# A change to a kernel

A Trainium2 kernel in Tile for eight cores. Each change is traced through the code before it is run; then its result is given, and at the end why.

## The inputs

From the reference program:

~~~python
D_MODEL = 2048
BATCH = 1
SEQ = 256
DEPTH = 1
GRID_W = 64
CTX_LEN = 256
N_MOD = 9
D_FF = 5504
A_HEADS = 8
A_HEAD_DIM = 128
A_DIM = A_HEADS * A_HEAD_DIM
A_CHUNK = 128
ROWS_PER_CHUNK = A_CHUNK // GRID_W
SSD_HEADS = 16
SSD_HEAD_DIM = 64
SSD_DIM = SSD_HEADS * SSD_HEAD_DIM
SSD_GROUPS = 2
SSD_HPG = SSD_HEADS // SSD_GROUPS
SSD_STATE = 128
SSD_CHUNK = 128
CONV_W = 5
XBC_DIM = SSD_DIM + 2 * SSD_GROUPS * SSD_STATE
MIX_DIM = A_DIM + SSD_DIM
IN_COLS = 2 * A_DIM + SSD_DIM + XBC_DIM + 2 * SSD_HEADS
EPS = 1e-6
kernel_name = 'hybrid_gmlp_ssd_macaron_prefix_block'
_first_inputs = setup_float32
_narrow_inputs = setup_float32
~~~

The reference program's inputs, by name, type and shape, before any split over the cores:

~~~text
x: bfloat16 [1, 256, 2048]
c: bfloat16 [1, 2048]
ctx: bfloat16 [1, 256, 2048]
c_ctx: bfloat16 [2048]
w_mod: bfloat16 [1, 2048, 18432]
b_mod: bfloat16 [1, 18432]
norm_ffn1: bfloat16 [1, 2048]
ffn1_w_gate: bfloat16 [1, 2048, 5504]
ffn1_w_up: bfloat16 [1, 2048, 5504]
ffn1_w_down: bfloat16 [1, 5504, 2048]
norm_mix: bfloat16 [1, 2048]
w_in: bfloat16 [1, 2048, 4640]
conv_w: bfloat16 [1, 5, 1536]
conv_b: bfloat16 [1, 1536]
dt_bias: bfloat16 [1, 2, 16]
a_log: bfloat16 [1, 2, 16]
d_skip: bfloat16 [1, 16]
ssd_norm_g: bfloat16 [1, 1024]
gmlp_norm_g: bfloat16 [1, 1024]
gmlp_norm_b: bfloat16 [1, 1024]
gmlp_w_s: bfloat16 [1, 8, 128, 128]
gmlp_b_s: bfloat16 [1, 8, 128]
w_out: bfloat16 [1, 2048, 2048]
norm_ffn2: bfloat16 [1, 2048]
ffn2_w_gate: bfloat16 [1, 2048, 5504]
ffn2_w_up: bfloat16 [1, 2048, 5504]
ffn2_w_down: bfloat16 [1, 5504, 2048]
norm_final: bfloat16 [2048]
~~~

## The kernel

This version passes the check below. Parts that the changes do not touch are left out, as marked.

~~~python
from contextlib import ExitStack
import concourse.bass as bass
import concourse.tile as tile
from concourse import mybir
BF = mybir.dt.bfloat16
U16 = mybir.dt.uint16
F32 = mybir.dt.float32
AF = mybir.ActivationFunctionType
OP = mybir.AluOpType
AX = mybir.AxisListType
ALL = ("core_a", "core_b", "hbm")
EPS = 1e-6
D = 2048
FF = 688
NSEM = 40
def input_shard_spec():
    return {
        "x": (None, None, ALL),
        "ctx": (None, None, ALL),
        "norm_ffn1": (None, ALL),
        "norm_mix": (None, ALL),
        "norm_ffn2": (None, ALL),
        "norm_final": (ALL,),
        "ffn1_w_gate": (None, None, ALL),
        "ffn1_w_up": (None, None, ALL),
        "ffn1_w_down": (None, ALL, None),
        "ffn2_w_gate": (None, None, ALL),
        "ffn2_w_up": (None, None, ALL),
        "ffn2_w_down": (None, None, ALL),
        "dt_bias": (None, None, ALL),
        "a_log": (None, None, ALL),
        "d_skip": (None, ALL),
        "ssd_norm_g": (None, ALL),
        "gmlp_norm_g": (None, ALL),
        "gmlp_norm_b": (None, ALL),
        "gmlp_w_s": (None, ALL, None, None),
        "gmlp_b_s": (None, ALL, None),
        "w_out": (None, None, ALL),
    }
def kernel(tc, ins, outs):
    nc = tc.nc
    with (
        tc.sbuf_pool(name="sb", bufs=1) as sb,
        tc.sbuf_pool(name="dn", bufs=1) as dn,
        tc.psum_pool(name="ps", bufs=1) as ps,
    ):
        with tc.manual_schedule(), ExitStack() as stack:
            _body(tc, nc, ins, outs[0], sb, ps, dn, stack)
def _body(tc, nc, ins, out, sb, ps, dn, stack):
    V, S, G, T, Y = nc.vector, nc.scalar, nc.gpsimd, nc.tensor, nc.sync
    def t(shape, dtype, name, **kw):
        return sb.tile(shape, dtype, name=name, **kw)
    doff = [0]
    def td(shape, dtype, name):
        n = 1
        for z in shape[1:]:
            n *= z
        n = (n * (2 if dtype == BF else 4) + 31) // 32 * 32
        o = doff[0]
        doff[0] += n
        assert doff[0] <= 24576, (name, doff[0])
        return dn.tile(shape, dtype, name=name, offset=o)
    def keep_warm(n, src, tag="tr"):
        pw = ps.tile([128, 256], F32, name="warm", tag=tag, bufs=2 if tag == "tr" else 4)
        for _ in range(n):
            T.matmul(pw[:], idb[:], src, start=True, stop=True)
    def pmm(shape=(128, 512), dtype=F32, name="mm"):
        return ps.tile(list(shape), dtype, name=name, tag="mm", bufs=4)
    def psm(shape, dtype=F32, name="sm"):
        return ps.tile(list(shape), dtype, name=name, tag="sm", bufs=2)
    def ptr(shape, dtype=BF, name="tr"):
        return ps.tile(list(shape), dtype, name=name, tag="tr", bufs=2)
    SS0 = [t([128, 8, 2], F32, f"SS0{w}") for w in range(2)]
    H = [t([128, 8, 516], BF, f"H{j}") for j in range(2)]
    RS = [[t([128, 8, 256 + 4 * h], BF, f"RS{h}{j}") for j in range(2)] for h in range(2)]
    XG = [[H[j][:, :, 258:514] for j in range(2)], [H[j][:, :, 0:256] for j in range(2)]]
    SSQ = [t([128, 8, 2], F32, f"SSQ{h}") for h in range(2)]
    SH3 = t([128, 8, 4], BF, "SH3")
    SH6 = t([128, 8, 4], BF, "SH6")
    CG = t([128, 8, 64], BF, "CG")
    VST = t([128, 8, 4], F32, "VST")
    SSG = t([128, 8, 2], F32, "SSG")
    SSQ2 = t([128, 8, 2], F32, "SSQ2")
    shared = [*SS0, *H, *RS[0], *RS[1], *SSQ, SH3, SH6, CG, VST, SSG, SSQ2]
    A2 = [H[0][:, :, 0:256], H[0][:, :, 258:514], H[1][:, :, 0:256], H[1][:, :, 258:514], RS[0][0][:], RS[0][1][:]]
    AO, SO = RS[0]
    BG = RS[0][1][:, :, 0:128]
    X2G = [RS[1][0][:, :, 0:256], RS[1][1][:, :, 0:256]]
    FIN = RS[1]
    cc = stack.enter_context(tc.collective(replica_groups=[list(range(8))], shared_outs=[z[:] for z in shared], sems=NSEM))
    chain = []
    def dep(a, b):
        tc.add_manual_dep(a.ins, b.ins.name, mybir.DependencyInfo(mybir.DependencyClass.Sync, mybir.DependencyReason.DATA), reason="order")
    def ld(out_, in_, after=None, lag=3):
        i = Y.dma_start(out=out_, in_=in_)
        if len(chain) >= lag:
            dep(i, chain[-lag])
        if after is not None:
            dep(i, after)
        chain.append(i)
        return i
    def ld3(dst, src, n, after=None):
        step = 16 // n
        for k in range(0, 16, step):
            ld(dst[:, k : k + step], src[:, k : k + step], after)
    stA = t([128, 8, 256], BF, "stA", tag="snd", bufs=2)
    stB = t([128, 8, 256], BF, "stB", tag="snd", bufs=2)
    xtok = stA[:, 0:4, :]
    crow = t([32, 128], BF, "crow")
    prow = t([64, 128], BF, "prow")
    V.memset(prow[:], 0.0)
    wrm = t([128, 16], F32, "wrm")
    V.memset(wrm[:], 0.0)
    S.dma_start(out=xtok[:, 0:2, :], in_=ins["x"][0].rearrange("(b p) d -> p b d", p=128))
    pid = Y.partition_id()
    G.dma_start(out=crow[0:16, :], in_=ins["c"][0].rearrange("(k p) -> k p", p=128))
    G.dma_start(out=crow[16:32, :], in_=ins["c_ctx"].rearrange("(k p) -> k p", p=128))
    S.activation(wrm[:], wrm[:], AF.Silu)
    gate1 = t([128, 16, FF], BF, "gate1", tag="gate")
    up1 = t([128, 16, FF], BF, "up1", tag="up")
    gv1 = ins["ffn1_w_gate"][0].rearrange("(kb p) n -> p kb n", p=128)
    alg = t([128, 4], BF, "alg")
    pidg = G.partition_id()
    pidv = V.partition_id()
    pidt = T.partition_id()
    quart = pidt % 4
    bm = ins["b_mod"][0].rearrange("(k n) -> k n", k=9)
    wmv = ins["w_mod"][0].rearrange("(kb p) n -> p kb n", p=128)
    def load_wmod(k, after=None, halves=None):
        if halves is not None:
            for q in range(2):
                ld(halves[q], wmv[:, 8 * q : 8 * q + 8, bass.ds(pid * 256 + k * 2048, 256)], after)
            return halves
        wm = sb.tile([128, 16, 256], BF, name=f"wm{k}", tag="wm", bufs=2)
        ld3(wm, wmv[:, :, bass.ds(pid * 256 + k * 2048, 256)], 2, after)
        return wm
    wm = {}
# ... lines 138 to 143 left out
    def load_w(wt, src, part=None, after=None):
        for a, b in ((0, 344), (344, FF)) if part is None else (((0, 344), (344, FF))[part],):
            ld3(wt[:, :, a:b], src[:, :, a:b], 4, after)
    idf = t([128, 128], F32, "idf")
    onf = t([128, 128], F32, "onf")
    LE = t([128, 128], F32, "LE")
    GE = t([128, 128], F32, "GE")
    LT = t([128, 128], F32, "LT")
    GT = t([128, 128], F32, "GT")
# ... lines 153 to 156 left out
    G.affine_select(out=idf[:], in_=idf[:], compare_op=OP.not_equal, fill=1.0, base=0, pattern=[[-1, 128]], channel_multiplier=1)
# ... lines 158 to 163 left out
    def late_params():
        for i, nme in ((1, "norm_mix"), (2, "norm_ffn2")):
            G.dma_start(out=prw2[2 * i : 2 * i + 2, :], in_=ins[nme][0].rearrange("(j p) -> j p", p=128))
        G.dma_start(out=prw2[6:7, :], in_=ins["ssd_norm_g"][:, :])
        G.dma_start(out=prw2[7:8, :], in_=ins["gmlp_norm_g"][:, :])
        G.dma_start(out=prw2[8:9, :], in_=ins["gmlp_norm_b"][:, :])
        grp = pidg // 4
        coff = [pidg * 128, grp * 128 + 1024, grp * 128 + 1280]
        for i in range(3):
            G.dma_start(out=prw2[10 + 6 * i : 15 + 6 * i, :], in_=ins["conv_w"][0][:, bass.ds(coff[i], 128)])
            G.dma_start(out=prw2[15 + 6 * i : 16 + 6 * i, :], in_=ins["conv_b"][:, bass.ds(coff[i], 128)])
        for h in range(2):
            G.dma_start(out=dsk[64 * h : 64 * h + 64, :], in_=ins["d_skip"][:, h : h + 1].partition_broadcast(64))
        G.dma_start(out=dtb[:], in_=ins["dt_bias"][0].rearrange("a b -> (a b)").partition_broadcast(128))
        G.dma_start(out=gfin[:], in_=ins["norm_final"][:].partition_broadcast(128))
        G.dma_start(out=wsr[:], in_=ins["gmlp_w_s"][0, 0])
        G.dma_start(out=bsr[:], in_=ins["gmlp_b_s"][0, 0].partition_broadcast(128))
# ... lines 181 to 189 left out
    if True:
        nsem = [0]
        def bcast(dst, src, pattern="R p f -> S p R f", a2a=False):
            sem = cc.sems[nsem[0]]
            nsem[0] += 1
            kw = {"rearrange": pattern} if a2a else {"repeat": pattern}
            inc = cc.remote_dma_broadcast_einops(dst, src, remote_sem=sem, **kw)
            cc.wait_inc(sem, inc, acquire=[dst])
        def rstd_cols(dst, src_sum, n, scale):
            G.tensor_scalar(dst, src_sum, scale, EPS, op0=OP.mult, op1=OP.add)
            G.tensor_tensor(out=dst, in0=dst, in1=mhalf[:, 0:n], op=OP.pow)
        ssq0 = t([128, 4], F32, "ssq0")
        junk = t([128, 256], F32, "junk")
        def stream_stats(w):
            for i in range(2 * w, 2 * w + 2):
                q_ = S.activation(junk[:], xtok[:, i, :], AF.Square, accum_out=ssq0[:, i : i + 1])
            bcast(SS0[w][:], ssq0[:, 2 * w : 2 * w + 2])
            return q_
        def stream_cols(w):
            p_ = ptr([128, 2, 256])
            for j in range(2):
                for i in range(2):
                    T.transpose(p_[:, j, i * 128 : i * 128 + 128], xtok[:, 2 * w + i, j * 128 : j * 128 + 128], idb[:])
            V.tensor_copy(xT[:, :, 256 * w : 256 * w + 256], p_[:])
        ssq_done = stream_stats(0)
        for j in range(2):
            G.dma_start(out=prow[9 * j : 9 * j + 9, :], in_=bm[:, bass.ds(pidg * 256 + j * 128, 128)])
        wm[0] = load_wmod(0, ssq_done)
        ld3(gate1[:, :, 0:256], gv1[:, :, 0:256], 2)
        xT = t([128, 2, 512], BF, "xT")
        xnT = stB[:, 0:4, :].rearrange("p (j a) b -> p j (a b)", j=2)
        xn = stA[:, 4:8, :]
# ... lines 222 to 228 left out
        def early_columns():
            p_ = ptr([128, 64])
            T.transpose(p_[:], prow[:], idb[0:64, 0:64])
            V.tensor_copy(pcol[:, 0:20], p_[:, 0:20])
        bmc = pcol[:, 0:18].rearrange("p (j k) -> p k j", j=2)
        modc = t([128, 9, 2, 2], F32, "modc")
        def mod_done(k, pm):
            V.tensor_tensor(out=modc[:, k], in0=pm[:], in1=bmc[:, k, :].unsqueeze(2).to_broadcast([128, 2, 2]), op=OP.add)
        def mod_cols(k, mid=None, new=None, late=False, between=None):
            pm = (new or psm)([128, 2, 2])
            for j in range(2):
                if j and between is not None:
                    between()
                for kb in range(16):
                    w_ = wm[k][kb // 8][:, kb % 8, :] if isinstance(wm[k], list) else wm[k][:, kb, :]
                    T.matmul(pm[:, j, :], w_[:, j * 128 : j * 128 + 128], cT[:, kb, :], start=kb == 0, stop=kb == 15)
            if mid is not None:
# ... lines 246 to 250 left out
        def scale_cols(i, k):
            V.tensor_scalar(Ac[:, i], modc[:, k], 1.0, None, op0=OP.add)
            g = pcol[:, 18 + 2 * i : 20 + 2 * i]
            V.tensor_tensor(out=Ac[:, i], in0=Ac[:, i], in1=g.unsqueeze(2).to_broadcast([128, 2, 2]), op=OP.mult)
        rc0 = t([128, 4], F32, "rc0")
        def normalise(w):
            rs0 = t([128, 2], F32, "rs0", bufs=2)
            V.tensor_reduce(out=rs0[:], in_=SS0[w][:].rearrange("p r f -> p f r"), axis=AX.X, op=OP.add)
            rstd_cols(rc0[:, 2 * w : 2 * w + 2], rs0[:], 2, 1.0 / D)
            for i in range(2 * w, 2 * w + 2):
                V.tensor_scalar(xn[:, i, :], xtok[:, i, :], rc0[:, i : i + 1], None, op0=OP.mult)
            p_ = ptr([128, 2, 256])
            for j in range(2):
                for i in range(2):
                    T.transpose(p_[:, j, i * 128 : i * 128 + 128], xn[:, 2 * w + i, j * 128 : j * 128 + 128], idb[:])
            return p_
        px = normalise(0)
        mod_cols(1, early_columns)
        scale_cols(0, 1)
        pm0 = [pmm([128, 2]) for _ in range(2)]
        for q in range(2):
            for j in range(2):
                for kb in range(8 * q, 8 * q + 8):
                    T.matmul(pm0[j][:], wm[0][:, kb, j * 128 : j * 128 + 128], cT[:, kb, :], start=kb == 0, stop=kb == 15)
        for j in range(2):
            V.tensor_tensor(out=modc[:, 0, j], in0=pm0[j][:], in1=bmc[:, 0, j : j + 1].to_broadcast([128, 2]), op=OP.add)
        hs = [[stB[:, 4 + 2 * w + j, :] for j in range(2)] for w in range(2)]
        def modulate(w, src):
            for j in range(2):
                i = V.tensor_scalar(hs[w][j], src[j], Ac[:, 0, j, w : w + 1], modc[:, 0, j, w : w + 1], op0=OP.mult, op1=OP.add)
                bcast(XG[1 - w][j], hs[w][j])
            return i
        hw = modulate(0, [px[:, j, :] for j in range(2)])
        keep_warm(13, xT[:, 0, 0:256])
        S.activation(negA[:], alg[:], AF.Exp)
        V.tensor_scalar(negA[:], negA[:], -1.0, None, op0=OP.mult)
        S.activation(wrm[:, 1:2], wrm[:, 0:1], AF.Silu)
        ld(xtok[:, 2:4, :], ins["ctx"][0].rearrange("(b p) d -> p b d", p=128), hw)
        stream_stats(1)
        ld3(up1[:, :, 0:256], uv1[:, :, 0:256], 2, hw)
        ld3(gate1[:, :, 256:FF], gv1[:, :, 256:FF], 2)
        ld3(up1[:, :, 256:FF], uv1[:, :, 256:FF], 2)
        def tail_pack(gt, ut, nm):
            tl = t([128, 16, 112], BF, nm, tag="tailw")
            G.memset(tl[:, :, 48:64], 0.0)
            G.tensor_copy(tl[:, :, 0:48], gt[:, :, 640:688])
            G.tensor_copy(tl[:, :, 64:112], ut[:, :, 640:688])
            return tl
        act1 = t([128, 5, 512], BF, "act1")
        act1t = t([128, 512], BF, "act1t")
        G.memset(act1t[32:64, :], 0.0)
        G.memset(act1t[64:128, :], 0.0)
        def act1_of(f):
            return act1[:, f, :] if f < 5 else act1t[:]
        def kblocks():
            return [(j, R) for j in range(2) for R in range(8)]
        HS = [slice(256, 512), slice(0, 256)]
        HW = [1, 0]
        def glu1(h, f, gs, us, n):
            sg = t([128, 256], F32, "sg", tag="k2", bufs=2)
            S.activation(sg[0:n, :], gs, AF.Silu)
            V.tensor_tensor(out=act1_of(f)[0:n, HS[h]], in0=us, in1=sg[0:n, :], op=OP.mult)
        def gu1_pair(h):
            pq4 = [pmm([128, 256]) for _ in range(4)]
            for i, wt in enumerate((gate1, up1)):
                ko = [[(j, R) for R in range(8)] for j in range(2)] if i == 0 else [[(j, R) for R in range(4 * q, 4 * q + 4) for j in range(2)] for q in range(2)]
                for q in range(2):
                    for f in range(2):
                        for n, (j, R) in enumerate(ko[q]):
                            T.matmul(pq4[2 * f + i][:], wt[:, 2 * R + j, f * 128 : f * 128 + 128], XG[h][j][:, R, :], start=q == 0 and n == 0, stop=q == 1 and n == 7)
            for f in range(2):
                glu1(h, f, pq4[2 * f][:], pq4[2 * f + 1][:], 128)
        def gu1_f(h, f, mid=None):
            pg, pu = pmm([128, 256]), pmm([128, 256])
            for wt, pp in ((gate1, pg), (up1, pu)):
                if wt is up1 and mid is not None:
                    mid()
                for n, (j, R) in enumerate(kblocks()):
                    T.matmul(pp[:], wt[:, 2 * R + j, f * 128 : f * 128 + 128], XG[h][j][:, R, :], start=n == 0, stop=n == 15)
            glu1(h, f, pg[:], pu[:], 128)
        def gu1_trio(h, mid):
            pl = [[pmm([128, 256]) for _ in range(3)], None]
            for i, wt in enumerate((gate1, up1)):
                if i:
                    pl[1] = [psm([128, 256]), psm([128, 256]), pmm([128, 256])]
                for q in range(2):
                    for f in range(2, 5):
                        for n, (j, R) in enumerate((j, R) for R in range(4 * q, 4 * q + 4) for j in range(2)):
                            T.matmul(pl[i][f - 2][:], wt[:, 2 * R + j, f * 128 : f * 128 + 128], XG[h][j][:, R, :], start=q == 0 and n == 0, stop=q == 1 and n == 7)
                        if i and q:
                            glu1(h, f, pl[0][f - 2][:], pl[1][f - 2][:], 128)
                if i == 0:
                    mid()
        def gu1_tail(h):
            pt = pmm([128, 256])
            for n, (j, R) in enumerate(kblocks()):
                T.matmul(pt[0:112, :], tail1[:, 2 * R + j, :], XG[h][j][:, R, :], start=n == 0, stop=n == 15)
            glu1(h, 5, pt[0:48, :], pt[64:112, :], 48)
        doff[0] = 0
        d1 = td([128, 6, D], BF, "d1")
        G.memset(d1[32:64, 5, :], 0.0)
        G.memset(d1[64:128, 5, :], 0.0)
        doff[0] = 0
        gu1_pair(1)
        stream_cols(1)
        def context_input():
            pcx = normalise(1)
            V.tensor_copy(xnT[:, :, 256:512], pcx[:])
            return modulate(1, [xnT[:, j, 256:512] for j in range(2)])
        mids = []
        gu1_trio(1, lambda: mids.append(context_input()))
        tail1 = tail_pack(gate1, up1, "tail1")
        late_params()
        gu1_tail(1)
        dv1 = ins["ffn1_w_down"][0]
        for f in range(5):
            ld(d1[:, f, :], dv1[f * 128 : f * 128 + 128, :], mids[0])
        ld(d1[0:48, 5, :], dv1[640:688, :])
        wm[2] = load_wmod(2)
        wm[4] = load_wmod(4)
        wiv = ins["w_in"][0].rearrange("(kb p) n -> p kb n", p=128)
        grpy = pid // 4
        wv = t([128, 16, 132], BF, "wv")
        wdt = t([128, 16, 32], BF, "wdt")
        wi = t([128, 5, 16, 128], BF, "wi")
        IXS, IB, IC, IZ, IU = range(5)
        o1, o2, o3 = 2048, 3072, 4608
        ld(wdt[:], wiv[:, :, o3 : o3 + 32])
        ld3(wv[:, :, 0:128], wiv[:, :, bass.ds(pid * 128 + 1024, 128)], 2)
        ld3(wi[:, IB], wiv[:, :, bass.ds(grpy * 128 + (o2 + 1024), 128)], 2)
        gate2 = t([128, 16, FF], BF, "gate2", tag="gate")
        up2 = t([128, 16, FF], BF, "up2", tag="up")
        def later_columns():
            p_ = ptr([128, 64])
            T.transpose(p_[:], prw2[:], idb[0:64, 0:64])
            V.tensor_copy(pcol[:, 20:46], p_[:, 2:28])
            for i in range(3):
                for tap in range(5):
                    G.tensor_scalar(cdg[:, i, tap, :], idf[:], pcol[:, 28 + 6 * i + tap : 29 + 6 * i + tap], None, op0=OP.mult)
            V.tensor_copy(dskf[:], dsk[:])
            V.tensor_scalar(ddg[:], idb[:], dskf[:], None, op0=OP.mult)
            p_ = ptr([128, 128])
            T.transpose(p_[:], wsr[:], idb[:])
            V.tensor_copy(wsT[:], p_[:])
        def spatial_bias():
            pw = psm([128, 128])
            T.matmul(pw[:], onb[:], wsT[:], start=True, stop=True)
            V.scalar_tensor_tensor(T2[:], pw[:], pcol[:, 26:27], bsr[:], op0=OP.mult, op1=OP.add)
        cdg = t([128, 3, 5, 128], BF, "cdg")
        dskf = t([128, 1], F32, "dskf")
        ddg = t([128, 128], BF, "ddg")
        wsT = t([128, 128], BF, "wsT")
        T2 = t([128, 128], F32, "T2")
        G2 = t([128, 2, 2], F32, "G2")
        x1 = [[t([128, 256], F32, f"x1_{h}{j}") for j in range(2)] for h in range(2)]
        sq = [[None, None], [None, None]]
        def down1(h, j):
            snd = t([128, 8, 256], BF, "snd", bufs=2)
            for s2 in range(4):
                if j == 0 and s2 == 0:
                    pds = [pmm([128, 256]) for _ in range(2)]
                    last = 4 if h == 0 else 5
                    early = [f for f in range(6) if f != last]
                    for f, q in [(f, q) for q in range(2) for f in early] + [(last, 0), (last, 1)]:
                        T.matmul(pds[q][:], d1[:, f, 256 * q : 256 * q + 128], act1_of(f)[:, HS[h]], start=f == 0, stop=f == last)
                    V.tensor_copy(snd[:, 0, :], pds[0][:])
                    S.copy(snd[:, 1, :], pds[1][:])
                    continue
                pd = pmm([128, 2, 256])
                for q in range(2):
                    blk = 2 * (2 * s2 + q) + j
                    for f in range(6):
                        T.matmul(pd[:, q, :], d1[:, f, blk * 128 : blk * 128 + 128], act1_of(f)[:, HS[h]], start=f == 0, stop=f == 5)
                if s2 % 2 == 0:
                    V.tensor_copy(snd[:, 2 * s2 : 2 * s2 + 2, :], pd[:])
                else:
                    i_ = S.copy(snd[:, 2 * s2 : 2 * s2 + 2, :], pd[:])
            bcast(RS[h][j][:, :, 0:256], snd[:], "R p S f -> S p R f", a2a=True)
            return i_
        def resid1(h, j):
            w = HW[h]
            pr = t([128, 256], F32, "rsum", tag="k1", bufs=4)
            V.tensor_reduce(out=pr[:], in_=RS[h][j][:, :, 0:256].rearrange("p r f -> p f r"), axis=AX.X, op=OP.add)
            V.scalar_tensor_tensor(x1[h][j][:], pr[:], G2[:, j, w : w + 1], xT[:, j, HS[h]], op0=OP.mult, op1=OP.add)
            xg = t([128, 256], BF, "xg", bufs=2)
            V.tensor_scalar(xg[:], x1[h][j][:], Ac[:, 1, j, w : w + 1], None, op0=OP.mult)
            bcast(XG[h][j], xg[:])
            sq[h][j] = t([128, 256], BF, f"sq_{h}{j}", tag=f"sq{j}")
            S.activation(sq[h][j][:], x1[h][j][:], AF.Square)
        def resid1b(h):
            pq = psm([128, 2])
            for tb in range(2):
                for j in range(2):
                    T.matmul(pq[:, tb : tb + 1], sq[h][j][:, tb * 128 : tb * 128 + 128], onb[:, 0:1], start=j == 0, stop=j == 1)
            sqs = t([128, 2], F32, "sqs", bufs=2)
            i = V.tensor_copy(sqs[:], pq[:])
            bcast(SSQ[h][:], sqs[:])
            return i
        gu1_pair(0)
        down1(1, 0)
        down1(1, 1)
        mod_cols(2)
        wm[3] = load_wmod(3)
        mod_cols(4)
        ld3(wi[:, IC], wiv[:, :, bass.ds(grpy * 128 + (o2 + 1280), 128)], 2)
        ld3(wi[:, IXS], wiv[:, :, bass.ds(pid * 128 + o2, 128)], 2)
        wm[5] = load_wmod(5)
        ld3(wi[:, IU], wiv[:, :, bass.ds(pid * 128, 128)], 2)
        ld3(wi[:, IZ], wiv[:, :, bass.ds(pid * 128 + o1, 128)], 2)
        later_columns()
        scale_cols(1, 4)
        V.tensor_scalar(G2[:], modc[:, 2], 0.5, None, op0=OP.mult)
        resid1(1, 0)
        resid1(1, 1)
        gu1_f(0, 2)
        spatial_bias()
        for d_ in range(2):
            V.tensor_copy(wv[:, :, 128 + 2 * d_ : 130 + 2 * d_], wdt[:, :, bass.ds(pidv * 2 + 16 * d_, 2)])
        wm[7] = load_wmod(7, halves=[RS[1][q][:, :, 0:256] for q in range(2)])
        def shift3():
            mod_cols(3)
            s3 = t([128, 4], BF, "s3")
            V.tensor_copy(s3[:], modc[:, 3].rearrange("p j w -> p (j w)"))
            bcast(SH3[:], s3[:])
        gu1_f(0, 3, shift3)
        def row_diag(rc, n, nm):
            dg = t([128, n, 128], F32, "dg" + nm, tag="k2" if n > 2 else "k1", bufs=2 if n > 2 else 4)
            for i in range(n):
                V.tensor_scalar(dg[:, i, :], idf[:], rc[:, i : i + 1], None, op0=OP.mult)
            return dg
        def row_bcast(dg, n, outs_):
            pb_ = psm([128, n, 128])
            for i in range(n):
                T.matmul(pb_[:, i, :], onf[:], dg[:, i, :], start=True, stop=True)
            for o, sc in outs_:
                if sc is V:
                    V.tensor_copy(o, pb_[:].rearrange("p a b -> p (a b)"))
                elif sc is None:
                    S.copy(o, pb_[:].rearrange("p a b -> p (a b)"))
                else:
                    S.activation(o, pb_[:].rearrange("p a b -> p (a b)"), AF.Copy, scale=sc)
        def sum_cores(src, n, nm):
            o = t([128, n], F32, nm)
            V.tensor_reduce(out=o[:], in_=src.rearrange("p r f -> p f r"), axis=AX.X, op=OP.add)
            return o
        rcol = [None, None]
        rball = t([128, 512], F32, "rball")
        def mixstats(h):
            sm_ = sum_cores(SSQ[h][:], 2, f"ssum{h}")
            rcol[h] = t([128, 2], F32, f"rcol{h}")
            rstd_cols(rcol[h][:], sm_[:], 2, 1.0 / D)
        def mixrow(h, dg):
            row_bcast(dg, 2, [(rball[:, 256 * HW[h] : 256 * HW[h] + 256], None if h else V)])
        resid1b(1)
        gu1_tail(0)
# ... lines 506 to 512 left out
        def shift_cols(i):
            pb = psm([128, 2])
            for n, (j, R) in enumerate(kblocks()):
                T.matmul(pb[:], wi[:, i, 2 * R + j, :], SH3[:, R, 2 * j : 2 * j + 2], start=n == 0, stop=n == 15)
            V.tensor_copy(bwi[:, i, :], pb[:])
        for j in range(2):
            V.tensor_copy(H[j][:, :, 256:258], SH3[:, :, 2 * j : 2 * j + 2])
        shift_cols(IB)
        shift_cols(IC)
        bv = t([128, 132], F32, "bv")
        bdc = t([128, 4], F32, "bdc")
        pb = psm([128, 4])
        for n, (j, R) in enumerate(kblocks()):
            T.matmul(pb[:], SH3[:, R, 2 * j + 1 : 2 * j + 2].to_broadcast([128, 128]), wv[:, 2 * R + j, 128:132], start=n == 0, stop=n == 15)
        V.tensor_tensor(out=bdc[:], in0=pb[:], in1=dtb[:], op=OP.add)
        pb = psm([128, 132])
        for n, (j, R) in enumerate(kblocks()):
            T.matmul(pb[:], SH3[:, R, 2 * j : 2 * j + 1].to_broadcast([128, 128]), wv[:, 2 * R + j, :], start=n == 0, stop=n == 15)
        V.tensor_copy(bv[:], pb[:])
        V.tensor_tensor(out=bv[:, 128:132], in0=bv[:, 128:132], in1=dtb[:], op=OP.add)
        shift_cols(IXS)
        sent = down1(0, 1)
        load_w(gate2, gv2, 1, sent)
        resid1(0, 0)
        def proj(i):
            pp = ps.tile([128, 257], F32, name="pz", tag="tr", bufs=2) if i == IZ else pmm([128, 257])
            for n, (j, R) in enumerate(kblocks()):
                T.matmul(pp[:], wi[:, i, 2 * R + j, :], H[j][:, R, 0:257], start=n == 0, stop=n == 15)
            V.tensor_copy(bwi[:, i, 0:1], pp[:, 256:257])
            return pp
        def proj_half(pp, i, w):
            for n, (j, R) in enumerate(kblocks()):
                T.matmul(pp[:, 256 * w : 256 * w + 256], wi[:, i, 2 * R + j, :], XG[1 - w][j][:, R, :], start=n == 0, stop=n == 15)
        def group_slice(i, n, off):
            pp = ps.tile([128, n], F32, name="grp", tag="tr", bufs=2)
            for m, (j, R) in enumerate(kblocks()):
                T.matmul(pp[:], wi[:, i, 2 * R + j, :], H[j][:, R, bass.ds(off, n)], start=m == 0, stop=m == 15)
            return pp
        def group_send(pp, i, n, dst, copy):
            o = t([128, n], BF, f"grp{i}")
            i_ = copy(o[:], pp[:])
            bcast(dst, o[:])
            return i_
        def grouped(src):
            return src[:, bass.ds((pidv // 4) * 4, 4), :]
        def pad(src, i):
            tmp = t([128, 256], F32, "ctmp", bufs=2)
            V.tensor_tensor(out=tmp[:].rearrange("p (q n) -> p q n", q=4), in0=grouped(src), in1=rball[:, 0:256].rearrange("p (q n) -> p q n", q=4), op=OP.mult)
            pt_ = t([128, 2, 260], BF, "cpad", bufs=2)
            G.memset(pt_[:, 0, 0:2], 0.0)
            G.memset(pt_[:, 0, 258:260], 0.0)
            V.tensor_scalar(pt_[:, 0, 2:258], tmp[:], bwi[:, i, 0:1], None, op0=OP.add)
            return pt_
        def pad2(pp, i):
            tmp = t([128, 512], F32, "ctmp2", tag="k2", bufs=2)
            if i == IB:
                V.tensor_tensor(out=tmp[:].rearrange("p (q n) -> p q n", q=4), in0=grouped(pp), in1=rball[:].rearrange("p (q n) -> p q n", q=4), op=OP.mult)
            else:
                V.tensor_tensor(out=tmp[:], in0=pp[:], in1=rball[:], op=OP.mult)
            pt_ = t([128, 2, 260], BF, "cpad", bufs=2)
            G.memset(pt_[:, :, 0:2], 0.0)
            G.memset(pt_[:, :, 258:260], 0.0)
            if i == IXS:
                S.activation(pt_[:, 0, 2:258], tmp[:, 0:256], AF.Identity, bias=bwi[:, i, 0:1])
            else:
                V.tensor_scalar(pt_[:, 0, 2:258], tmp[:, 0:256], bwi[:, i, 0:1], None, op0=OP.add)
            V.tensor_scalar(pt_[:, 1, 2:258], tmp[:, 256:512], bwi[:, i, 1:2], None, op0=OP.add)
            return pt_
        def conv(pt_, i):
            pc = pmm([128, 256])
            for tap in range(5):
                T.matmul(pc[:], cdg[:, i, tap, :], pt_[:, 0, tap : tap + 256], start=tap == 0, stop=tap == 4)
            return pc
        def conv2(pt_, i):
            pc = pmm([128, 512])
            for tap in range(5):
                T.matmul(pc[:].rearrange("p (w n) -> p w n", w=2), cdg[:, i, tap, :], pt_[:, :, tap : tap + 256], start=tap == 0, stop=tap == 4)
            return pc
        def silu2(pc, i):
            o = td([128, 512], BF, f"cv{i}")
            for w in range(2):
                ws = slice(256 * w, 256 * w + 256)
                S.activation(o[:, ws], pc[:, ws], AF.Silu, bias=pcol[:, 33 + 6 * i : 34 + 6 * i])
            return o
        def tokmajor(src):
            p__ = ptr([128, 4, 128])
            for tb in range(4):
                T.transpose(p__[:, tb, :], src[:, tb * 128 : tb * 128 + 128], idb[:])
            return p__
        def softplus_b(dts, a):
            V.tensor_tensor(out=a[:], in0=dts[:], in1=negA[:].unsqueeze(1).to_broadcast([128, 2, 4]), op=OP.mult)
        def softplus_a(raw, h, both=True):
            dts = t([128, 2, 4], F32, f"dts{h}")
            S.activation(dts[:], raw[:], AF.Softplus)
            a = t([128, 2, 4], F32, f"aa{h}")
            if both:
                softplus_b(dts, a)
            return dts, a
        rawx = t([128, 2, 4], F32, "rawx")
        gvt = td([128, 2, 128], F32, "gvt")
        vst = t([128, 4], F32, "vst")
        pv = []
        for tb in range(2):
            pp = pmm([128, 132])
            for n, (j, R) in enumerate(kblocks()):
                T.matmul(pp[:], XG[1][j][:, R, tb * 128 : tb * 128 + 128], wv[:, 2 * R + j, :], start=n == 0, stop=n == 15)
            pv.append(t([128, 132], F32, "pv", bufs=2))
            V.scalar_tensor_tensor(pv[tb][:], pp[:], rcol[1][:, tb : tb + 1], bv[:], op0=OP.mult, op1=OP.add)
            V.tensor_copy(rawx[:, tb, :], pv[tb][:, 128:132])
        dtx, ax = softplus_a(rawx, 1, False)
        group_send(group_slice(IC, 64, quart * 64), IC, 64, CG[:], S.copy)
        for tb in range(2):
            S.activation(gvt[:, tb, :], pv[tb][:, 0:128], AF.Gelu, accum_out=vst[:, 2 * tb : 2 * tb + 1])
            S.activation(junk[:, 0:128], gvt[:, tb, :], AF.Square, accum_out=vst[:, 2 * tb + 1 : 2 * tb + 2])
        bcast(VST[:], vst[:])
        resid1(0, 1)
        softplus_b(dtx, ax)
        pu = proj(IU)
        ut = t([128, 256], F32, "ut", tag="k1", bufs=4)
        V.tensor_tensor(out=ut[:], in0=pu[:, 0:256], in1=rball[:, 0:256], op=OP.mult)
        gu = td([128, 256], F32, "gu")
        S.activation(gu[:], ut[:], AF.Gelu, bias=bwi[:, IU, 0:1])
        pz = proj(IZ)
        sqc = resid1b(0)
        zt = t([128, 256], F32, "zt", tag="k1", bufs=4)
        V.tensor_tensor(out=zt[:], in0=pz[:, 0:256], in1=rball[:, 0:256], op=OP.mult)
        E = [td([128, 4, 128], BF, f"E{c}") for c in range(2)]
        EA = [td([128, 4, 128], BF, f"EA{c}") for c in range(2)]
        pe = psm([128, 5, 4])
        T.matmul(pe[:, 0:2, 0:2], LE[:], ax[:, :, 0:2], start=True, stop=True)
        T.matmul(pe[:, 0:2, 2:4], GE[:], ax[:, :, 2:4], start=True, stop=True)
        T.matmul(pe[:, 2:4, :], onf[:], ax[:], start=True, stop=True)
        T.matmul(pe[:, 4, 0:2], GT[:], ax[:, 0, 0:2], start=True, stop=True)
        T.matmul(pe[:, 4, 2:4], LT[:], ax[:, 1, 2:4], start=True, stop=True)
        pacs = []
        for c in range(2):
            pac = pmm([128, 4, 128])
            pacs.append(pac)
            for i in range(4):
                T.matmul(pac[:, i, :], ax[:, c, i : i + 1].to_broadcast([128, 128]), (LE if i < 2 else GE)[:], start=True, stop=True)
        pBs = group_slice(IB, 128, quart * 128 + (quart // 2) * 2)
        ptC = pad(CG[:], IC)
# ... lines 655 to 659 left out
        for c in range(2):
# ... lines 661 to 663 left out
            if c == 0:
                bsent = group_send(pBs, IB, 128, BG, V.tensor_copy)
            S.activation(EA[c][:], pacs[c][:], AF.Exp)
            S.activation(E[c][:], sg_[:], AF.Exp)
        wo = t([128, 16, 256], BF, "wo", tag="wm", bufs=2)
        ld3(wo, ins["w_out"][0].rearrange("(kb p) n -> p kb n", p=128), 2, sqc)
        h6 = [t([128, 8, 256], BF, "h6", tag="snd", bufs=2) for _ in range(2)]
        wm[6] = load_wmod(6, halves=[z[:] for z in h6])
        load_w(up2, uv2)
        def mask_decays(c, eng):
            for i in range(4):
                eng.scalar_tensor_tensor(E[c][:, i, :], E[c][:, i, :], dtx[:, c, i : i + 1], (LE if i < 2 else GE)[:], op0=OP.mult, op1=OP.mult)
        raw = t([128, 2, 4], F32, "rawc")
        praw = []
# ... lines 678 to 684 left out
        pcC = conv(ptC, IC)
        pX = pmm([128, 512])
        proj_half(pX, IXS, 0)
        for tb in range(2):
            V.scalar_tensor_tensor(raw[:, tb, :], praw[tb][:], rcol[0][:, tb : tb + 1], bdc[:], op0=OP.mult, op1=OP.add)
        dgm0 = row_diag(rcol[0], 2, "m0")
        dtc, ac = softplus_a(raw, 0)
        S.activation(wrm[:, 2:3], wrm[:, 0:1], AF.Exp)
        mixrow(0, dgm0)
        proj_half(pX, IXS, 1)
# ... lines 695 to 697 left out
        for tb in range(2):
            T.matmul(pe[:, tb, 0:2], GT[:], ac[:, tb, 0:2], start=True, stop=tb == 1)
            if tb == 0:
                T.matmul(pe[:, tb, 0:2], onf[:], ac[:, 1, 0:2], start=False, stop=True)
            T.matmul(pe[:, tb, 2:4], LT[:], ac[:, tb, 2:4], start=True, stop=tb == 0)
            if tb == 1:
                T.matmul(pe[:, tb, 2:4], onf[:], ac[:, 0, 2:4], start=False, stop=True)
        for d_ in range(2):
            V.tensor_tensor(out=wx[:, 2 * d_ : 2 * d_ + 2], in0=wx[:, 2 * d_ : 2 * d_ + 2], in1=dtx[:, d_, 2 * d_ : 2 * d_ + 2], op=OP.mult)
# ... lines 707 to 712 left out
        V.tensor_tensor(out=m2[:], in0=mu[:], in1=mu[:], op=OP.mult)
# ... lines 714 to 718 left out
        S.activation(we[:], pe[:], AF.Exp)
        S.activation(wrm[:, 1:2], wrm[:, 0:1], AF.Silu)
        pcX = conv2(ptX, IXS)
        cvX = silu2(pcX, IXS)
        ptB = pad2(BG, IB)
        cx = td([128, 256], BF, "cx")
        S.activation(cx[:], pcC[:], AF.Silu, bias=pcol[:, 33 + 6 * IC : 34 + 6 * IC])
        zs = td([128, 256], F32, "zs")
        vn = t([128, 2, 128], BF, "vn")
        for tb in range(2):
            V.tensor_scalar(vn[:, tb, :], gvt[:, tb, :], mu[:, tb : tb + 1], rv[:, tb : tb + 1], op0=OP.subtract, op1=OP.mult)
        EC = [td([128, 4, 128], BF, f"EC{c}") for c in range(2)]
        def ec_products(c):
            G.tensor_tensor(out=EC[c][:], in0=EA[c][:], in1=cx[:, c * 128 : c * 128 + 128].unsqueeze(1).to_broadcast([128, 4, 128]), op=OP.mult)
        ec_products(0)
        pm_ = pmm([128, 256])
        for tb in range(2):
            T.matmul(pm_[:, tb * 128 : tb * 128 + 128], vn[:, tb, :], wsT[:], start=True, stop=True)
        pcB = conv2(ptB, IB)
        cvB = silu2(pcB, IB)
        S.activation(zs[:], zt[:], AF.Silu, bias=bwi[:, IZ, 0:1])
        V.tensor_tensor(out=we[:], in0=we[:], in1=dtc[:], op=OP.mult)
# ... lines 741 to 746 left out
        for tb in range(2):
            V.scalar_tensor_tensor(sT[:, tb * 128 : tb * 128 + 128], pm_[:, tb * 128 : tb * 128 + 128], pcol[:, 25:26], T2[:], op0=OP.mult, op1=OP.add)
        ao = t([128, 256], BF, "ao")
        V.tensor_tensor(out=ao[:], in0=sT[:], in1=gu[:], op=OP.mult)
        bcast(AO[:], ao[:])
        btk = td([128, 4, 128], BF, "btk")
        M = E
        pPs = []
        def b_products():
            pbt = tokmajor(cvB)
            S.copy(btk[:], pbt[:])
            for c in range(2):
                tk = slice(c * 128, c * 128 + 128)
                pPs.append(psm([128, 128]))
                T.matmul(pPs[c][:], cvB[:, tk], cx[:, tk], start=True, stop=True)
        pxt = tokmajor(cvX)
        xtk = td([128, 2, 128], BF, "xtk")
        V.tensor_copy(xtk[:], pxt[:, 0:2, :])
        xw = [td([128, 2, 4, 64], BF, f"xw{c}") for c in range(2)]
        xwx = td([128, 4, 64], BF, "xwx")
        for c in range(2):
            for tb in range(2):
# ... lines 769 to 782 left out
        b_products()
        pm7 = mod_cols(7, new=pmm, late=True)
        for c in range(2):
            V.tensor_tensor(out=E[c][:], in0=E[c][:], in1=pPs[c][:].unsqueeze(1).to_broadcast([128, 4, 128]), op=OP.mult)
        zsg = td([128, 256], F32, "zsg")
        V.tensor_scalar(zsg[:], zs[:], pcol[:, 24:25], None, op0=OP.mult)
        bgu = t([128, 6, 2], F32, "bgu")
        mod_done(7, pm7)
        scale_cols(2, 7)
        x1A = [td([128, 256], F32, f"x1A{j}") for j in range(2)]
        keep_warm(4, xT[:, 0, 0:256], "mm")
        SP = [td([128, 4, 64], BF, f"SP{c}") for c in range(2)]
        for c in range(2):
            far = slice(2 - 2 * c, 4 - 2 * c)
            pS = pmm([128, 4, 64])
            for tb in range(2):
                T.matmul(pS[:].rearrange("p a b -> p (a b)"), btk[:, 2 + tb, :], xw[c][:, tb].rearrange("p a b -> p (a b)"), start=tb == 0, stop=tb == 1)
                if tb == 0:
                    T.matmul(pS[:, far, :].rearrange("p a b -> p (a b)"), btk[:, 1 - c, :], xwx[:, far, :].rearrange("p a b -> p (a b)"), start=False, stop=False)
            S.copy(SP[c][:], pS[:])
        yT = [pmm([128, 128], name=f"yT{c}") for c in range(2)]
        def y_skip(c):
            for hh in range(2):
                T.matmul(yT[c][64 * hh : 64 * hh + 64, :], ddg[:, 64 * hh : 64 * hh + 64], cvX[:, c * 128 : c * 128 + 128], start=True, stop=False)
        def y_local(c, last):
            for hh in range(2):
                for d_ in range(2):
                    T.matmul(yT[c][64 * hh : 64 * hh + 64, :], xtk[:, c, 64 * hh : 64 * hh + 64], M[c][:, 2 * d_ + hh, :], start=False, stop=last and d_ == 1)
        def y_state(c, last):
            for hh in range(2):
                for d_ in range(2):
                    T.matmul(yT[c][64 * hh : 64 * hh + 64, :], SP[c][:, 2 * d_ + hh, :], EC[c][:, 2 * d_ + hh, :], start=False, stop=last and d_ == 1)
        y_skip(0)
        y_skip(1)
        keep_warm(2, xT[:, 0, 0:256], "mm")
        y_state(0, False)
        y_local(0, True)
        y_state(1, False)
        y_local(1, True)
        yo = t([128, 256], BF, "yo")
        V.tensor_copy(wrm[:, 8:16], AO[:, :, 0])
# ... lines 824 to 834 left out
        def attn_out(j):
            for R in range(8):
                T.matmul(pa[j][:], wo[:, R, j * 128 : j * 128 + 128], AO[:, R, :], start=R == 0, stop=False)
        attn_out(0)
        def state_sums():
            pq = psm([128, 2])
            for tb in range(2):
                T.matmul(pq[:, tb : tb + 1], ysq[:, tb * 128 : tb * 128 + 128], onb[:, 0:1], start=True, stop=True)
            sqs = t([128, 2], F32, "sqs", bufs=2)
            V.tensor_copy(sqs[:], pq[:])
            bcast(SSG[:], sqs[:])
# ... lines 846 to 877 left out
        V.tensor_tensor(out=m5A[:], in0=modc[:, 5, :, 0], in1=Ac[:, 2, :, 0], op=OP.mult)
# ... lines 879 to 892 left out
        for j in range(2):
            p__ = ps.tile([128, 2, 128], F32, name="trf", tag="tr", bufs=2)
# ... lines 895 to 910 left out
        for R in range(8):
# ... lines 912 to 915 left out
        def glu2(f, gq, uq, n_):
            V.tensor_copy(bgu[0:n_, f, 0:1], gq[:, 256:257])
            V.tensor_copy(bgu[0:n_, f, 1:2], uq[:, 256:257])
            gs, us = gq[:, 0:256], uq[:, 0:256]
            tg = t([128, 256], F32, "tg", tag="k1", bufs=4)
            tu = t([128, 256], F32, "tu", tag="k1", bufs=4)
            V.tensor_tensor(out=tg[0:n_, :], in0=gs, in1=rb2[0:n_, :], op=OP.mult)
            S.activation(tg[0:n_, :], tg[0:n_, :], AF.Silu, bias=bgu[0:n_, f, 0:1])
            V.tensor_tensor(out=tu[0:n_, :], in0=us, in1=rb2[0:n_, :], op=OP.mult)
            a_ = act2[0:n_, f, :] if f < 5 else act2t[0:n_, :]
            V.scalar_tensor_tensor(a_, tu[0:n_, :], bgu[0:n_, f, 1:2], tg[0:n_, :], op0=OP.add, op1=OP.mult)
            bcast(A2[f] if f < 5 else A2[f][0:48, :, 0:256], a_)
# ... lines 928 to 945 left out
        for n, (j, R) in enumerate(kblocks()):
# ... lines 947 to 964 left out
        def fin_stats(tb):
            ss = t([128, 1], F32, "ssf", bufs=2)
            V.tensor_reduce(out=ss[:], in_=FIN[tb][:, :, 256 : 258 + 2 * tb].bitcast(F32), axis=AX.XY, op=OP.add)
            S.activation(ss[:], ss[:], AF.Sqrt, scale=1.0 / D, bias=epsc[:])
            V.reciprocal(rfin[:, tb : tb + 1], ss[:])
        def fin_out(tb, a, b, eng):
            if eng is V:
                V.tensor_scalar(ots[tb][:, a:b, :], FIN[tb][:, a:b, 0:256], rfin[:, tb : tb + 1], None, op0=OP.mult)
            else:
                S.activation(ots[tb][:, a:b, :], FIN[tb][:, a:b, 0:256], AF.Copy, scale=rfin[:, tb : tb + 1])
            q_ = S if eng is S and tb else Y
            q_.dma_start(out=out[0, tb * 128 : tb * 128 + 128, a * 256 : b * 256], in_=ots[tb][:, a:b, :].rearrange("p r f -> p (r f)"))
# ... lines 977 to 997 left out
~~~

## The check

Each version is built for the chip and then run in the instruction-level simulator with its race detector on. The run must end, and the outputs must be finite and agree with the reference within bounds. A version can fail by a data race, a semaphore race, a deadlock, NaN or inf, wrong values, a read of memory that it has not written, or a refusal by the build. The simulator fills memory that was never written with NaN and refuses most reads of bytes that still belong to an earlier tile. Tile gives a tile its slot at its first write; tiles of one tag take their slots in the order in which the code first writes them, while other ready work may be reordered; a deadlock over slots is found when the kernel is built.

## Change 1, to the kernel above

~~~diff
--- before.py
+++ after.py
@@ -23,7 +23,6 @@
         "norm_final": (ALL,),
         "ffn1_w_gate": (None, None, ALL),
         "ffn1_w_up": (None, None, ALL),
-        "ffn1_w_down": (None, ALL, None),
         "ffn2_w_gate": (None, None, ALL),
         "ffn2_w_up": (None, None, ALL),
         "ffn2_w_down": (None, None, ALL),
@@ -72,7 +71,8 @@
         return ps.tile(list(shape), dtype, name=name, tag="tr", bufs=2)
     SS0 = [t([128, 8, 2], F32, f"SS0{w}") for w in range(2)]
     H = [t([128, 8, 516], BF, f"H{j}") for j in range(2)]
-    RS = [[t([128, 8, 256 + 4 * h], BF, f"RS{h}{j}") for j in range(2)] for h in range(2)]
+    RS = [[t([128, 9 - h, 256 + 4 * h], BF, f"RS{h}{j}") for j in range(2)] for h in range(2)]
+    TG = [RS[0][1], RS[0][0]]
     XG = [[H[j][:, :, 258:514] for j in range(2)], [H[j][:, :, 0:256] for j in range(2)]]
     SSQ = [t([128, 8, 2], F32, f"SSQ{h}") for h in range(2)]
     SH3 = t([128, 8, 4], BF, "SH3")
@@ -82,9 +82,9 @@
     SSG = t([128, 8, 2], F32, "SSG")
     SSQ2 = t([128, 8, 2], F32, "SSQ2")
     shared = [*SS0, *H, *RS[0], *RS[1], *SSQ, SH3, SH6, CG, VST, SSG, SSQ2]
-    A2 = [H[0][:, :, 0:256], H[0][:, :, 258:514], H[1][:, :, 0:256], H[1][:, :, 258:514], RS[0][0][:], RS[0][1][:]]
-    AO, SO = RS[0]
-    BG = RS[0][1][:, :, 0:128]
+    A2 = [H[0][:, :, 0:256], H[0][:, :, 258:514], H[1][:, :, 0:256], H[1][:, :, 258:514], RS[0][0][:, 0:8, :], RS[0][1][:, 0:8, :]]
+    AO, SO = [z[:, 0:8, :] for z in RS[0]]
+    BG = RS[0][1][:, 0:8, 0:128]
     X2G = [RS[1][0][:, :, 0:256], RS[1][1][:, :, 0:256]]
     FIN = RS[1]
     cc = stack.enter_context(tc.collective(replica_groups=[list(range(8))], shared_outs=[z[:] for z in shared], sems=NSEM))
@@ -286,6 +286,9 @@
         V.tensor_scalar(negA[:], negA[:], -1.0, None, op0=OP.mult)
         S.activation(wrm[:, 1:2], wrm[:, 0:1], AF.Silu)
         ld(xtok[:, 2:4, :], ins["ctx"][0].rearrange("(b p) d -> p b d", p=128), hw)
+        for z in RS[0]:
+            for a in (32, 96):
+                G.memset(z[a : a + 32, :, :], 0.0)
         stream_stats(1)
         ld3(up1[:, :, 0:256], uv1[:, :, 0:256], 2, hw)
         ld3(gate1[:, :, 256:FF], gv1[:, :, 256:FF], 2)
@@ -298,8 +301,6 @@
             return tl
         act1 = t([128, 5, 512], BF, "act1")
         act1t = t([128, 512], BF, "act1t")
-        G.memset(act1t[32:64, :], 0.0)
-        G.memset(act1t[64:128, :], 0.0)
         def act1_of(f):
             return act1[:, f, :] if f < 5 else act1t[:]
         def kblocks():
@@ -346,10 +347,13 @@
             for n, (j, R) in enumerate(kblocks()):
                 T.matmul(pt[0:112, :], tail1[:, 2 * R + j, :], XG[h][j][:, R, :], start=n == 0, stop=n == 15)
             glu1(h, 5, pt[0:48, :], pt[64:112, :], 48)
+            bcast(TG[h][0:48, 1:9, :], act1t[0:48, HS[h]])
+            bcast(TG[h][64:112, 0:8, :], act1t[0:48, HS[h]])
         doff[0] = 0
-        d1 = td([128, 6, D], BF, "d1")
-        G.memset(d1[32:64, 5, :], 0.0)
-        G.memset(d1[64:128, 5, :], 0.0)
+        d1 = td([128, 5, D], BF, "d1")
+        d1t = td([128, 4, 256], BF, "d1t")
+        for a in (32, 96):
+            G.memset(d1t[a : a + 32, :, :], 0.0)
         doff[0] = 0
         gu1_pair(1)
         stream_cols(1)
@@ -364,8 +368,9 @@
         gu1_tail(1)
         dv1 = ins["ffn1_w_down"][0]
         for f in range(5):
-            ld(d1[:, f, :], dv1[f * 128 : f * 128 + 128, :], mids[0])
-        ld(d1[0:48, 5, :], dv1[640:688, :])
+            ld(d1[:, f, :], dv1[bass.ds(pid * FF + f * 128, 128), :], mids[0])
+        for e in range(2):
+            ld(d1t[64 * e : 64 * e + 48, :, :], dv1.rearrange("(q e n) c -> e n q c", q=4, e=2)[e, 640:688, :, bass.ds(pid * 256, 256)])
         wm[2] = load_wmod(2)
         wm[4] = load_wmod(4)
         wiv = ins["w_in"][0].rearrange("(kb p) n -> p kb n", p=128)
@@ -409,29 +414,37 @@
             for s2 in range(4):
                 if j == 0 and s2 == 0:
                     pds = [pmm([128, 256]) for _ in range(2)]
-                    last = 4 if h == 0 else 5
-                    early = [f for f in range(6) if f != last]
-                    for f, q in [(f, q) for q in range(2) for f in early] + [(last, 0), (last, 1)]:
+                    last = 4
+                    for f, q in [(f, q) for q in range(2) for f in range(last)] + [(last, 0), (last, 1)]:
                         T.matmul(pds[q][:], d1[:, f, 256 * q : 256 * q + 128], act1_of(f)[:, HS[h]], start=f == 0, stop=f == last)
                     V.tensor_copy(snd[:, 0, :], pds[0][:])
                     S.copy(snd[:, 1, :], pds[1][:])
                     continue
+                if h == 0 and j == 0 and s2 == 3:
+                    for jj in range(2):
+                        tail_rows(0, jj)
                 pd = pmm([128, 2, 256])
                 for q in range(2):
                     blk = 2 * (2 * s2 + q) + j
-                    for f in range(6):
-                        T.matmul(pd[:, q, :], d1[:, f, blk * 128 : blk * 128 + 128], act1_of(f)[:, HS[h]], start=f == 0, stop=f == 5)
+                    for f in range(5):
+                        T.matmul(pd[:, q, :], d1[:, f, blk * 128 : blk * 128 + 128], act1_of(f)[:, HS[h]], start=f == 0, stop=f == 4)
                 if s2 % 2 == 0:
                     V.tensor_copy(snd[:, 2 * s2 : 2 * s2 + 2, :], pd[:])
                 else:
                     i_ = S.copy(snd[:, 2 * s2 : 2 * s2 + 2, :], pd[:])
-            bcast(RS[h][j][:, :, 0:256], snd[:], "R p S f -> S p R f", a2a=True)
+            bcast(RS[h][j][:, 0:8, 0:256], snd[:], "R p S f -> S p R f", a2a=True)
             return i_
+        def tail_rows(h, j):
+            w = HW[h]
+            pt = pmm([128, 256])
+            for q in range(4):
+                T.matmul(pt[:], d1t[:, q, j * 128 : j * 128 + 128], TG[h][:, 2 * q + 1, :], start=q == 0, stop=q == 3)
+            V.scalar_tensor_tensor(x1[h][j][:], pt[:], G2[:, j, w : w + 1], xT[:, j, HS[h]], op0=OP.mult, op1=OP.add)
         def resid1(h, j):
             w = HW[h]
             pr = t([128, 256], F32, "rsum", tag="k1", bufs=4)
-            V.tensor_reduce(out=pr[:], in_=RS[h][j][:, :, 0:256].rearrange("p r f -> p f r"), axis=AX.X, op=OP.add)
-            V.scalar_tensor_tensor(x1[h][j][:], pr[:], G2[:, j, w : w + 1], xT[:, j, HS[h]], op0=OP.mult, op1=OP.add)
+            V.tensor_reduce(out=pr[:], in_=RS[h][j][:, 0:8, 0:256].rearrange("p r f -> p f r"), axis=AX.X, op=OP.add)
+            V.scalar_tensor_tensor(x1[h][j][:], pr[:], G2[:, j, w : w + 1], x1[h][j][:], op0=OP.mult, op1=OP.add)
             xg = t([128, 256], BF, "xg", bufs=2)
             V.tensor_scalar(xg[:], x1[h][j][:], Ac[:, 1, j, w : w + 1], None, op0=OP.mult)
             bcast(XG[h][j], xg[:])
@@ -460,6 +473,8 @@
         later_columns()
         scale_cols(1, 4)
         V.tensor_scalar(G2[:], modc[:, 2], 0.5, None, op0=OP.mult)
+        for j in range(2):
+            tail_rows(1, j)
         resid1(1, 0)
         resid1(1, 1)
         gu1_f(0, 2)
@@ -531,6 +546,7 @@
         V.tensor_copy(bv[:], pb[:])
         V.tensor_tensor(out=bv[:, 128:132], in0=bv[:, 128:132], in1=dtb[:], op=OP.add)
         shift_cols(IXS)
+        V.tensor_copy(wrm[:, 8:16], RS[0][0][:, 0:8, 0])
         sent = down1(0, 1)
         load_w(gate2, gv2, 1, sent)
         resid1(0, 0)
~~~

### Trace

1. Hunks in diff order:
 - `ffn1_w_down` leaves the shard spec.
 - `RS[0][*]` grows from 8 to 9 slots, and `TG` names `RS[0]` swapped.
 - `A2`, `AO`, `SO` and `BG` are cut to slots 0:8.
 - Four G memsets touch `RS[0]` partitions 32:64 and 96:128.
 - The `act1t` memsets go.
 - `gu1_tail` gains two broadcasts (two more entries of `cc.sems` per call).
 - `d1` shrinks to 5 blocks, and `d1t` [128, 4, 256] is added with its zeros and loads.
 - `down1` runs five f-blocks and calls `tail_rows(0, jj)` before s2 = 3.
 - `tail_rows` is new (tag "mm"); `resid1` accumulates on `x1`.
 - `tail_rows(1, j)` is called before `resid1(1, 0)`.
 - A V copy from `RS[0][0]` into `wrm` precedes `down1(0, 1)`.

2. Weights. With no spec entry each core holds all 5504 rows, as `w_in` is already read whole. `dv1[bass.ds(pid * FF + f * 128, 128), :]` starts at 0 on core 0; on core 7 with f = 4 it covers 4816+512 = 5328 to 5456, in bounds. The tail source is 4·2·688 = 5504 rows; `[e, 640:688, :, ds(pid*256, 256)]` is [48, 4, 256], matching `d1t[64*e : 64*e+48]`. Row block (q, e) is rank 2q+e. Columns pid·256 + j·128 equal old blk = 2R+j times 128. Both agree.

3. Does the tail pair ranks correctly? Rank R lands at slot R+1 in partitions 0:48 and at slot R in 64:112. The matmul reads slot 2q+1: the lower half is rank 2q, the upper rank 2q+1. For q = 0: slot 1, ranks 0 and 1; q = 2: slot 5, ranks 4 and 5; q = 3: slot 7, ranks 6 and 7. This matches e = 0 and e = 1 in `d1t`.

4. Can K = 128 read unwritten bytes? In odd slots of `TG`, 0:48 and 64:112 arrive remotely; 48:64 and 112:128 come from the memsets over all nine slots. The same rows of `d1t` are memset before the loads of 0:48 and 64:112. Slot 0 of partitions 0:32 and slot 8 of 64:96 stay unwritten, but 2q+1 is never 0 or 8. Both operands are fully defined.

5. `act1t` zeros removed: `act1_of(5)` now appears only in `glu1` with `[0:n, ...]`, n = 48, and the broadcasts send 0:48. Every `down1` loop stops at f = 4. In the first block, f = 0..3 run for both q, then (4,0) and (4,1); start is f 0 and stop is f 4, in two separate "mm" tiles. No group is left open.

6. Space in `dn`: 5·2048·2 = 20480, plus 4·256·2 = 2048, gives 22528 ≤ 24576. `RS[0]` adds 2·512 = 1024 bytes. The old `d1` took 24576, so td's running offset for this phase falls by 2048. Later td tiles may lie over `d1t`, whose last read is `tail_rows(0, ...)`, ahead of them in program order.

7. Could a remote tail write hit a core's memset of rows 32:48? A sender reaches `gu1_tail(1)` on TensorE after `gu1_trio(1, ...)`, whose mid runs the transposes of `normalise(1)`. Those need `SS0[1]` from every core, and `stream_stats(1)` stands after the memsets. So the chain needs the stats broadcast to follow its own core's memsets. Which queue issues it is not printed; from GpSimd it follows them in that queue, which the Trainium skill describes as strict FIFO per Q7, with a warning that the cores are no barrier to each other. The printed code does not fully close this, but the placement directly before `stream_stats(1)` fits it. It stays a residual risk.

8. Does `down1(0, 0)` on a fast core overwrite `RS[0][0]` = `TG[1]` while a slow core still reads it in `tail_rows(1, ...)`? The fast core's `tail_rows(0, jj)` runs before its s2 = 3 matmuls and waits for `TG[0]` from all ranks. A slow core sends `TG[0]` in `gu1_tail(0)`, behind its `tail_rows(1, ...)` on TensorE; the Trainium skill (the TensorE page) states that matmuls start and complete in program order. The s2 = 3 result feeds `S.copy` into `snd`, and the broadcast needs all of `snd`. The chain is complete whatever lines 506 to 512 hold besides the call.

9. Does `down1(0, 1)` overwrite `RS[0][1]` = `TG[0]` too early? `V.tensor_copy(wrm[:, 8:16], RS[0][0][:, 0:8, 0])` waits for every rank's `down1(0, 0)`, each sent after that rank's `tail_rows(0, 0)` and `(0, 1)`. The V copies filling the next `snd` queue behind it. Shapes are [128, 8] on both sides. The new copy is the fence.

10. The removed dependency: `down1(1, ...)` no longer waits for the tail activation. Were `XG[1]` readers protected through it? `resid1(1, ...)` sends over `XG[1]` after all `RS[1]` contributions arrive; each sender's tail matmuls precede its `down1` matmuls on TensorE, so those reads are finished. `XG[0]` follows the same pattern: `gu1_tail(0)` precedes the printed `down1(0, 1)`, and the sends of `resid1(0, ...)` wait on `RS[0]` arrivals.

11. `x1`: `tail_rows(1, j)` follows the `G2` write and precedes `resid1`; `tail_rows(0, jj)` precedes `resid1(0, ...)`. The sum becomes G2·tail + xT + G2·reduce, equal to the old one. V takes one PSUM input, `pt`. The in-place use of `x1` has the same address pattern for input and output. `down1` names `tail_rows` before its def, but the h = 0 call comes later.

12. Deadlock? All cores send `TG[1]` in `gu1_tail(1)` before waiting in `tail_rows(1, ...)`, and `TG[0]` in `gu1_tail(0)` before `down1(0, 0)`. The "mm" tiles are evacuated by V at once. No cycle is visible.

13. Semaphores: `NSEM = 40`, and four are added. Printed calls: stats 2, modulate 4, down1 4, resid1 4, resid1b 2, SH3 1, CG/VST/BG 3, AO 1, SSG 1, glu2 6, making 28. Left-out sends into SO, SH6, X2G, SSQ2 and FIN plausibly add about 7. With four that is near 39; the exact total cannot be formed from the printed lines.

14. Remaining uses: `AO` and `SO` as slices keep 8 slots for `AO[:, R, :]`, and `A2[5][0:48, :, 0:256]` is 8 by 256. Nothing breaks here.

15. Weighing: indices, zeros and both reuse fences close. The riskiest new access is the remote tail write over memset rows, closed mainly by the stats broadcast standing after the memsets; the semaphore count is second. Neither is shown to fail, so a pass is expected.

Verdict before the run: it passes the check (chance of passing: 77 in 100).

### Result

The version failed with a data race.

~~~text
concourse.bass_interp.WorkerRaceCondition: Worker process crashed during simulation: 1 (exit code 1), 2 (exit code 1), 3 (exit code 1), 4 (exit code 1), 5 (exit code 1), 6 (exit code 1), 7 (exit code 1), 8 (exit code 1)
Worker 1 raised bass_rust.RaceCondition: Multi-core race on RS00_109: prior op issued by core 0, current op issued by core 2 (detected on core 0)
WRITE(RS00_109) without proper synchronization with prior op WRITE(RS00_109) which is core 0 Pool instruction #14, but this WRITE is only synchronized with core 0 Pool instructions through #13.
Prior Instruction I-316 :  PL Memset out=[dt.bfloat16@RS00_109_set+73728:[[2304, 32], [1, 2304]]] mode=Const constant=0  layer=timed_kernel
Current Instruction I-590 :  PL RemoteDMABroadcastHostgenTriggerAnt wait:S[DVE_88]>=34 out=[dt.bfloat16@RS00_109_set+256:[[2304, 48], [1, 2048]]] in=[dt.bfloat16@act1t_331_set:[[512, 48], [1, 256]]] contiguous_bytes=512 remote_sem=107 remote_sem_name=collective_6_88 local_sem_update=SyncUpdate(sync_type='semaphore', id=164, ant_name='DMAHOSTGEN3_88', update_mode='sem-add-imm', update_value=16, update_reg=None) src_stride_d=0 src_stride_i=262144 src_stride_j=0 dst_stride_s=512 dst_stride_i=262144 dst_stride_j=0 dim_i=48 dim_j=1 dst_shared=False cce=0 cce_dtype=0 replica_group_size=8 port_peer_o [cut]
Prior Instruction Traceback:
File "kernel.py", line 47, in kernel
_body(tc, nc, ins, outs[0], sb, ps, dn, stack)
File "kernel.py", line 291, in _body
G.memset(z[a : a + 32, :, :], 0.0)
Current Instruction Traceback:
File "kernel.py", line 47, in kernel
_body(tc, nc, ins, outs[0], sb, ps, dn, stack)
File "kernel.py", line 368, in _body
gu1_tail(1)
~~~

## Trying a fix

Step 7 weighed this pair but let queue position stand for completion. The prior write, core 0 Pool #14, is the added memset of `RS[0][0]` rows 32:64 (73728 = 32 * 2304). The current one, issued by core 2, is `gu1_tail(1)` writing rows 0:48 from slot 1; rows 32:48 collide. `stream_stats(1)` sends `ssq0`, which ScalarE makes, so its arrival proves no memset finished. `act1t` needs `XG[1]` from all cores, hence each core's `normalise(0)` and its Pool `pow`; the memsets come after that, so the order stops at #13. All four memsets share the slip. They must precede a Pool result that every tail send depends on: before `normalise(0)`, whose `rc0` feeds `modulate(0)` and so `XG[1]`.

~~~diff
--- before.py
+++ after.py
@@ -265,4 +265,7 @@
                     T.transpose(p_[:, j, i * 128 : i * 128 + 128], xn[:, 2 * w + i, j * 128 : j * 128 + 128], idb[:])
             return p_
+        for z in RS[0]:
+            for a in (32, 96):
+                G.memset(z[a : a + 32, :, :], 0.0)
         px = normalise(0)
         mod_cols(1, early_columns)
@@ -287,7 +290,4 @@
         S.activation(wrm[:, 1:2], wrm[:, 0:1], AF.Silu)
         ld(xtok[:, 2:4, :], ins["ctx"][0].rearrange("(b p) d -> p b d", p=128), hw)
-        for z in RS[0]:
-            for a in (32, 96):
-                G.memset(z[a : a + 32, :, :], 0.0)
         stream_stats(1)
         ld3(up1[:, :, 0:256], uv1[:, :, 0:256], 2, hw)
~~~

Each sender's `act1t` reads all eight slots of `XG[1]`, and each slot follows its owner's `pow` in `normalise(0)`, now counted after the four memsets. Both tail broadcasts are then ordered on every core. No tile, semaphore or byte is added, and no printed line between the new place and the old one uses `RS[0]`. The remaining risk is a second fault behind this one, mainly in the reuse of `RS[0]` by `down1(0, ...)`, whose fences recount as complete, or in left-out lines. Chance of passing: 83 in 100.

The patched version passed the check.

The run confirms the order for `RS[0][0]`; the patched version was not run on a chip. "All four memsets share the slip" is false: `gu1_tail(0)` writes `RS[0][1]` and needs `XG[0]`, hence `normalise(1)`'s `pow`, already behind the memsets. So moving those two was not needed. "They must precede a Pool result" is too narrow: a VectorE result would do if it waited for the memsets, by reading the zeroed bytes or because the memsets ran on VectorE ahead of it. The patch cures the fault; all four memsets now stand ahead of the first `rstd_cols` in Pool's queue.

## Why change 1 failed

The deciding rule is the message's count: a send orders a peer behind a memset only if the send waits, through its data, by a semaphore or behind an explicit drain, until the memset is counted as finished. The send's own later place in Pool's queue is issue order. The Trainium skill's GPSIMD page agrees that completion gates only what waits on the instruction's semaphore.

Before the change the tail's zeros lay in `act1t` and `d1`, which no peer writes, and no printed line wrote `RS[0]` locally before peers did.

On a chip only the checker objects, likely: the memsets precede a full exchange and many matmuls, though no printed wait guarantees it (not run).

The trace in hindsight. Step 7 had the exact pair and then let it go: "The printed code does not fully close this, but the placement directly before `stream_stats(1)` fits it." It took a send queued after a memset on Pool to carry the memset's completion to the peers, while citing the warning that the cores are no barrier to each other. Step 15 repeated it as "closed mainly by the stats broadcast standing after the memsets".

Two more facts were there to be used. No printed instruction between the memsets and `gu1_tail(1)` reads `RS[0]`, and `cc.wait_inc` executes nothing by default, so it adds no hold on Pool either.

Step 13's 28 sums correctly, but its label "Printed calls" is false: the calls of `down1(0, 0)`, of `state_sums` (the SSG send) and of `glu2` (six sends) are not printed, so the printed calls make 20. The patched version keeps the fences of steps 8 and 9 and the four extra semaphores, and it passed with them.

To carry over. When a local memset prepares a buffer that peers later write, find the send by which the peers learn of it, and check that this send waits for the memset's completion, through its data, by a semaphore or behind an explicit drain. The send's own later place in Pool's queue does not count; a Pool result that follows the memset and that the send's data waits for does.
